# A change to a kernel

A Trainium2 kernel in raw Bass. Each change is traced through the code before it is run; then its result is given, and at the end why.

## The inputs

From the reference program:

~~~python
D_MODEL = 1024
BATCH = 1
SEQ = 512
DEPTH = 2
DEC_BATCH = 8
DEC_SEQ = 1
PAST_LEN = 4096
PAGE_SIZE = 128
CHUNK = 128
A_GROUPS = 4
D_A = D_MODEL // 2
A_GROUP_DIM = D_A // A_GROUPS
D_B = D_MODEL // 2
CONV_B_WIDTH = 3
D_C = D_MODEL // 2
CONV_C_WIDTH = 31
N_BRANCHES = 3
D_BR = D_MODEL // 2
D_IN = 2 * D_A + 3 * D_B + 2 * D_C + N_BRANCHES * D_MODEL
N_KEYS = 128
N_EXPERTS = N_KEYS * N_KEYS
PEER_HEADS = 8
PEER_TOPK = 16
D_KEY = 256
D_KEY_HALF = D_KEY // 2
PEER_BLOCK = 128
EPS = 1e-6
kernel_name = "gated_branch_chunkmlp_shortconv_conformer_peer_decode"
_drawn_inputs = setup_inputs
def setup_inputs(seed: int = 0) -> dict:
    key = jax.random.key(seed)
    ks = jax.random.split(key, 30)
    f32 = jnp.float32
    nrm = lambda k, shape, s: jax.random.normal(k, shape, f32) * s
    return {
        "x_prompt": nrm(ks[0], (BATCH, SEQ, D_MODEL), 1.0),
        "x_sample": nrm(ks[1], (DEC_BATCH, DEC_SEQ, D_MODEL), 1.0),
        "c_prompt": nrm(ks[2], (BATCH, D_MODEL), 1.0),
        "c_sample": nrm(ks[3], (DEC_BATCH, D_MODEL), 1.0),
        "state_conv_b": nrm(ks[4], (DEPTH, DEC_BATCH, CONV_B_WIDTH - 1, D_B), 0.5),
        "state_conv_c": nrm(ks[5], (DEPTH, DEC_BATCH, CONV_C_WIDTH - 1, D_C), 0.5),
        "norm_g": 1.0 + nrm(ks[6], (DEPTH, 2, D_MODEL), 0.1),
        "final_g": 1.0 + nrm(ks[7], (D_MODEL,), 0.1),
        "ada_w": nrm(ks[8], (DEPTH, D_MODEL, 6 * D_MODEL), 0.5 * D_MODEL ** -0.5),
        "ada_b": nrm(ks[9], (DEPTH, 6 * D_MODEL), 0.05),
        "w_in": nrm(ks[10], (DEPTH, D_MODEL, D_IN), D_MODEL ** -0.5),
        "ln_a_g": 1.0 + nrm(ks[11], (DEPTH, D_A), 0.1),
        "ln_a_b": nrm(ks[12], (DEPTH, D_A), 0.1),
        "w_spatial": nrm(ks[13], (DEPTH, A_GROUPS, CHUNK, CHUNK), CHUNK ** -0.5),
        "b_spatial": 1.0 + nrm(ks[14], (DEPTH, A_GROUPS, CHUNK), 0.1),
        "conv_b_w": nrm(ks[15], (DEPTH, CONV_B_WIDTH, D_B), CONV_B_WIDTH ** -0.5),
        "conv_c_w": nrm(ks[16], (DEPTH, CONV_C_WIDTH, D_C), CONV_C_WIDTH ** -0.5),
        "conv_c_b": nrm(ks[17], (DEPTH, D_C), 0.1),
        "ln_c_g": 1.0 + nrm(ks[18], (DEPTH, D_C), 0.1),
        "ln_c_b": nrm(ks[19], (DEPTH, D_C), 0.1),
        "w_branch": nrm(ks[20], (DEPTH, N_BRANCHES, D_BR, D_MODEL), D_BR ** -0.5),
        "w_out": nrm(ks[21], (DEPTH, D_MODEL, D_MODEL), D_MODEL ** -0.5),
        "peer_w_query": nrm(ks[22], (DEPTH, D_MODEL, PEER_HEADS * D_KEY), D_MODEL ** -0.5),
        "peer_sub_keys": nrm(ks[23], (DEPTH, PEER_HEADS, 2, N_KEYS, D_KEY_HALF), D_KEY_HALF ** -0.5),
        "peer_u": nrm(ks[24], (DEPTH, N_EXPERTS, D_MODEL), D_MODEL ** -0.5),
        "peer_v": nrm(ks[25], (DEPTH, N_EXPERTS, D_MODEL), PEER_HEADS ** -0.5),
    }
def setup_inputs(seed=0):
    import zlib
    import numpy as np
    out = dict(_drawn_inputs(seed))
    spreads = {}
    factors = {'b_spatial': 2.833, 'ln_c_g': 2.865, 'ln_c_b': 3.403}
    for name, (base, spread) in spreads.items():
        noise = np.random.default_rng([zlib.crc32(name.encode()), seed]).standard_normal(out[name].shape)
        drawn = base * np.exp(spread * noise) if base else spread * noise
        out[name] = __import__('jax').numpy.asarray(drawn.astype(out[name].dtype))
    for name, factor in factors.items():
        out[name] = (out[name] * factor).astype(out[name].dtype)
    return out
~~~

## The kernel

This version passes the check below. Parts that the changes do not touch are left out, as marked.

~~~python
from contextlib import ExitStack
import concourse.bass as bass
from concourse import mybir
F32 = mybir.dt.float32
F32R = mybir.dt.float32r
U32 = mybir.dt.uint32
ALU = mybir.AluOpType
ACT = mybir.ActivationFunctionType
AX_X = mybir.AxisListType.X
P = 128
D = 1024
KC = D // P
SEQ = 512
NS = 8
T = SEQ + NS
HT = T // 2
H1P = SEQ - HT
NC = 1 + NS
DEPTH = 2
BC = 4
WB, WC = 3, 31
EPS = 1e-6
NMOD = 6 * KC
# ... lines 24 to 28 left out
RT_TOK, RT_N = 98, 4
ROUTED = RT_N + 1
PIECES = 11
GS = 7
# ... lines 33 to 55 left out
assert DEPTH == 2
TILE_STEP = {4 * FIRST_BATCHES + n: at for n, at in enumerate(
    [(0, w) for w in steps_of(OWN_PAIRS + NEXT_PAIRS) + [GAP_2] * KC] + [(1, w) for w in [GAP_1] * 4 + steps_of(LAST_PAIRS) + [GAP_2] * KC])}
assert sorted(TILE_STEP) == list(range(4 * FIRST_BATCHES, NMOD * DEPTH))
AT_GAP_2 = [[g for g in sorted(TILE_STEP) if TILE_STEP[g] == (l, GAP_2)] for l in range(DEPTH)]
assert all(a[0] % 4 == 0 for a in AT_GAP_2)
HELD = KC - 2
# ... lines 63 to 68 stand in the diff
    n = RAW_TILES.index(g)
    return RAW_TILES[n - 2] if n >= 2 else None
def loads_at(l, w):
    return [g for g in RAW_TILES if TILE_STEP[g][0] == l and TILE_STEP.get(before(g)) == (l, w - 1)]
# ... lines 73 to 117 left out
class Steps:
    def __init__(self, eng, sem):
        self.eng, self.sem, self.n = eng, sem, 0
    def do(self, ins):
        ins.then_inc(self.sem, 1)
        self.n += 1
    def settle(self):
        self.eng.wait_ge(self.sem, self.n)
    def link(self, ins):
        self.do(ins)
        self.settle()
    def restart(self):
        if self.n:
            self.settle()
# ... lines 132 to 134 left out
def build(nc, stream, x_t, c_t, final_g, ada_params, params, hist_b, hist_c, sub_keys,
# ... lines 136 to 140 left out
    hid_elems = hid_tok.rearrange("p j t -> (p j t)").unsqueeze(1)
    stream = stream.rearrange("l n p k m -> (l n) p k m")
    with ExitStack() as ctx:
        def sb(stack, name, shape, dt=F32):
            return stack.enter_context(nc.sbuf_tensor(name, shape, dt))
        def sem(name):
            return ctx.enter_context(nc.semaphore(name))
        raw = sb(ctx, "raw", [P, 4, KC, P])
        w_hi = sb(ctx, "w_hi", [P, 4, KC, P], F32R)
        w_lo = sb(ctx, "w_lo", [P, 4, KC, P], F32R)
        a_hi = sb(ctx, "a_hi", [P, KC * T], F32R)
        a_lo = sb(ctx, "a_lo", [P, KC * T], F32R)
        x = sb(ctx, "x", [P, KC, T])
        par = sb(ctx, "par", [P, NPAR])
        ada_par = sb(ctx, "ada_par", [P, DEPTH, NMOD + 2 * KC])
        ada_row = sb(ctx, "ada_row", [P, 512])
        group_sum = sb(ctx, "group_sum", [P, NC])
        cond_silu = sb(ctx, "cond_silu", [P, KC, CW])
        mod = sb(ctx, "mod", [P, NMOD, NC])
        mod_scale = sb(ctx, "mod_scale", [P, 2, KC, NC])
        fin_g = sb(ctx, "fin_g", [P, KC])
        ident = sb(ctx, "ident", [P, P])
# ... lines 163 to 168 stand in the diff
        tmp8 = sb(ctx, "tmp8", [P, NS])
        first = ExitStack()
        cond = sb(first, "cond", [P, KC, NC])
        iota_u = sb(first, "iota_u", [P, P], U32)
# ... lines 173 to 175 left out
        prod_c = sb(samples_c, "prod_c", [P, NS, WC])
# ... lines 177 to 179 left out
        rstd = sb(trunk, "rstd", [P, T])
        merged = sb(trunk, "merged", [P, KC, T])
        glu = sb(trunk, "glu", [P, BC, WC - 1 + SEQ])
        glu_s = sb(trunk, "glu_s", [P, BC, NS, WC])
        ys = sb(trunk, "ys", [P, 3, BC, T])
        taps = ExitStack()
        mix_t = sb(taps, "mix_t", [P, SEQ])
# ... lines 187 to 194 left out
        vs_t = sb(trunk, "vs_t", [P, BC, NS])
# ... lines 196 to 198 left out
        cin = sb(early, "cin", [P, BC, WB - 1 + SEQ])
        cin_s = sb(early, "cin_s", [P, BC, NS, WB])
        prod_s = sb(early, "prod_s", [P, BC, NS, WB])
# ... lines 202 to 213 left out
        rows = sb(peer, "rows", [P, ROWS, D])
        acc_tok = sb(peer, "acc_tok", [P, D])
# ... lines 216 to 221 left out
        tmp64 = hid_pick[:, 0:KC * NS].rearrange("p (d t) -> p d t", d=KC)
# ... lines 223 to 268 left out
        pg = ctx.enter_context(nc.psum_tensor("pg", [P, 2, 2, 512], F32))
        pm = ctx.enter_context(nc.psum_tensor("pm", [P, 4, 512], F32))
# ... lines 271 to 275 left out
        par_in = sem("par_in")
        keys_in = sem("keys_in")
        consts = sem("consts")
        passed = sem("passed")
# ... lines 280 to 286 stand in the diff
        v_prod, v_gelu, v_stats, v_std, v_ready = (sem(n) for n in ("v_prod", "v_gelu", "v_stats", "v_std", "v_ready"))
        trunk_init, mask_done = sem("trunk_init"), sem("mask_done")
        fac_ready, fac_used = sem("fac_ready"), sem("fac_used")
        u_ready = sem("u_ready")
# ... lines 291 to 316 left out
        counts_from_one = [mod_taken, lo_ready, *pg_free, s_prod, s_copied, *hid_out, *g_out, g_free, rt_ready, rt_prod]
# ... lines 318 to 322 left out
        def act_chunk(t, k, h):
            return t[:, k * T + h * HT:k * T + (h + 1) * HT]
        def ring(hi, slot):
            return (w_hi if hi else w_lo)[:, slot]
        def gated_parts(g):
            if g % 2:
                return tuple(t[:, 0:4 * ND].rearrange("p (j t) -> p j t", j=4) for t in (a_hi, a_lo))
            return h_hi0, h_lo0
        def group_in(g):
            return (hid_in2, gate_in2) if g % 3 == 2 else (hid_in01[:, g % 3], gate_in01[:, g % 3])
        def bank(d):
            return pg[:, d // 2, d % 2] if d < 4 else pm[:, d - 4]
        gate_parts = pm[:, :, :].rearrange("p b (t z j) -> p j z (b t)", t=2, z=2)
# ... lines 336 to 341 stand in the diff
            merged[:, :, :].rearrange("p k t -> p (k t)"), ys[:, :, :, :].rearrange("p b c t -> p (b c t)"))), last_first[:, :, :, :]]
        gap_tiles = [t[:, 0:KC * P].rearrange("p (k m) -> p k m", k=KC) for z in range(2) for t in (
            hid_in01[:, z].rearrange("p j t -> p (j t)"), gate_in01[:, z].rearrange("p b x -> p (b x)"))]
        def square_of(j, n):
            if j == 0:
                return sq[:, n, :] if n < 2 else ys[:, 2, n - 2, :] if n < 6 else glu[:, n - 6, 0:T]
            return sq[:, n, :] if n < 2 else merged[:, n - 2, :]
# ... lines 349 to 351 left out
        def ada_bank(b):
            if b < FIRST_BATCHES:
                return pg[:, b // 2, b % 2]
            return pg[:, 1, 0] if in_gap(4 * b) else pm[:, 2 + b % 2]
        PARTS = ((0, 0, HT, 0, HT), (1, 0, H1P, HT, SEQ))
        block = ctx.enter_context(nc.Block())
        @block.sync
        def _(sp):
# ... lines 360 to 373 left out
            for l in range(DEPTH):
                if l == 0:
                    sp.dma_start(fin_g[:, :], final_g).then_inc(fin_in, 16)
# ... lines 377 to 404 left out
        def _(pool):
            own = Steps(pool, own_pool)
            own.do(pool.memset(ident[:, :], 0.0))
            own.do(pool.memset(ones[:, :], 1.0))
            own.do(pool.memset(eps_t[:, :], EPS))
            own.do(pool.memset(cond_silu[:, :, NC:CW], 0.0))
# ... lines 411 to 413 left out
            own.settle()
            own.do(pool.affine_select(out=ident[:, :], in_=ident[:, :], compare_op=ALU.not_equal, fill=1.0,
# ... lines 416 to 418 left out
            own.settle()
            own.link(pool.tensor_tensor(group_sum[:, :], ident[:, 0:NC], ident[:, CW:CW + NC], ALU.add))
            for n in range(2, GROUPS):
                own.link(pool.tensor_tensor(group_sum[:, :], group_sum[:, :], ident[:, n * CW:n * CW + NC], ALU.add))
            pool.sem_inc(consts, 1)
            own.restart()
            for l in range(DEPTH):
# ... lines 426 to 441 left out
                own.settle()
# ... lines 443 to 448 left out
                own.settle()
# ... lines 450 to 452 left out
                pool.dma_start(v_out[bass.ds(l, 1)].rearrange("o s d -> (o s) d"), v_tok[P - NS:P, 4, :]).then_inc(early_out, 16)
                pool.wait_ge(cin_ready, l + 1)
                pool.sem_inc(passed, 1)
                pool.dma_start(hb_p[bass.ds(l, 1)].rearrange("o p c w -> p (o c) w"), cin[:, :, SEQ:SEQ + WB - 1]).then_inc(early_out, 16)
# ... lines 457 to 460 left out
                pool.dma_start(hc_p[bass.ds(l, 1)].rearrange("o p c w -> p (o c) w"), glu[:, :, SEQ:SEQ + WC - 1]).then_inc(late_out, 16)
# ... lines 462 to 464 left out
                pool.wait_ge(a_part, (l + 1) * (2 * KC))
# ... lines 466 to 477 left out
                def one_lo(n):
                    pool.wait_ge(one_hi_ready, l * NSUB + (n + 1))
                    g = g_lo[:, n * GS:(n + 1) * GS].unsqueeze(2).to_broadcast([P, GS, P])
                    own.link(pool.tensor_tensor(one_j[:, n % 2, 1], one_j[:, n % 2, 1].bitcast(F32), g, ALU.mult))
# ... lines 482 to 498 left out
            pool.wait_ge(early_out, DEPTH * 16 * (2 + BC))
            pool.wait_ge(late_out, DEPTH * 16 * (1 + BC))
        @block.scalar
        def _(act):
            own = Steps(act, own_act)
            def split(l, q, k):
                s = k % 4
                act.wait_ge(raw_in[s], (l * RAW_PER_SLOT + q + (1 + k // 4)) * 16)
                act.copy(ring(True, s), raw[:, s]).then_inc(hi_ready, 1)
            def read_product(l, m, g, dst, func, **kw):
                act.wait_ge(prod, l * NM + m)
                for h in range(2):
                    own.do(act.activation(dst(h), pg[:, g % 2, h, 0:HT], func, **kw))
                own.settle()
                act.sem_inc(pg_free[g % 2], 1)
            def square(l, base, n):
                k = n if base else UPDATE_ORDER[n]
                if l and base == 0:
                    act.wait_ge(x_upd, (l - 1) * KC + n + 1)
                    if n == 0:
                        act.wait_ge(x_smp, l)
# ... lines 520 to 527 stand in the diff
                act.wait_ge(ada_used, 4 * (b + 1))
                if b:
                    act.wait_ge(ada_prod, b)
                own.link(act.copy(ada_row[:, :], ada_bank(b)))
                act.sem_inc(ada_row_ready, 1)
# ... lines 533 to 540 left out
            def load_held(l, n):
                act.wait_ge(y_ready, (l + 1) * 3)
                act.sem_inc(passed, 1)
                layer, at = divmod(AT_GAP_2[l][2 + n], NMOD)
                act.dma_start(held_tiles[:, n], stream[layer * (NMOD + NT) + at]).then_inc(held_in, 16)
# ... lines 546 to 549 left out
            def ada_after(l, w):
                for b in batches_at(l, w):
                    ada_rows(b)
            def modulate(l, w):
                shift = 3 * KC * w
                nth = (l * 2 + w) * (KC + 1)
                def prompt(k, n):
# ... lines 557 to 578 stand in the diff
            act.wait_ge(consts, 1)
            own.link(act.activation(cond_silu[:, :, 0:NC], cond[:, :, :], ACT.Silu))
            act.sem_inc(silu_ready, 1)
            own.restart()
            for l in range(DEPTH):
                if l == 0:
# ... lines 585 to 598 stand in the diff
                        square(l, 0, n)
                    act.wait_ge(prod, (l - 1) * NM + (M_ED + NBLK))
                    split(l, 0, 3)
                    std(l, 0, 1.0 / D)
# ... lines 603 to 609 left out
                for t in range(5):
# ... lines 611 to 614 left out
                    own.link(act.activation(v_tok[:, t, :], pm[:, t % 4, :], ACT.Gelu_apprx_tanh))
                    act.sem_inc(v_gelu, 1)
                for k in range(4):
                    split(l, 1, k)
                act.wait_ge(v_stats, l + 1)
                own.link(act.activation(v_rstd[:, :], v_mv[:, :, 1], ACT.Sqrt, bias=eps_t[:, 0:1]))
                act.sem_inc(v_std, 1)
                for c in range(BC):
                    ada_before(l, T_U + c)
                    read_product(l, T_U + c + 1, c, lambda h, c=c: ys[:, 1, c, h * HT:(h + 1) * HT], ACT.Gelu_apprx_tanh)
                    split(l, 2, c)
                    ada_after(l, T_U + c)
                act.sem_inc(u_ready, 1)
                for c in range(BC):
# ... lines 629 to 632 left out
                    read_product(l, n + 1, 0, lambda h, c=c: fac[:, c % 2, h * HT:(h + 1) * HT], ACT.Copy)
                    act.sem_inc(fac_ready, 1)
                    split(l, 1, 8 + 2 * c)
# ... lines 636 to 638 left out
                    split(l, 1, 8 + 2 * c + 1)
                    ada_after(l, n + 1)
                for c in range(BC):
# ... lines 642 to 645 left out
                    read_product(l, n + 1, 0, lambda h, c=c: fac[:, c % 2, h * HT:(h + 1) * HT], ACT.Sigmoid)
                    act.sem_inc(fac_ready, 1)
                    split(l, 1, 16 + 2 * c)
                    if c == 0:
                        act.wait_ge(vt_prod, l + 1)
                        for g in range(BC):
                            own.do(act.copy(vs_t[:, g, :], pm[:, 0, g * P + P - NS:g * P + P]))
                        own.settle()
                        act.sem_inc(vt_ready, 1)
                    act.wait_ge(prod, l * NM + (n + 2))
                    split(l, 1, 16 + 2 * c + 1)
                for c in range(BC):
                    ada_before(l, T_BB + c)
                    act.wait_ge(prod, l * NM + (T_BB + c + 1))
                    split(l, 7, c)
                    ada_after(l, T_BB + c)
                own.restart()
                def merged_hi(ks):
                    for k in ks:
                        act.wait_ge(merged_ready, l * KC + (k + 1))
                        act.copy(a_hi[:, k * T:(k + 1) * T], merged[:, k, :]).then_inc(mhi_ready, 1)
                act.wait_ge(early_out, (l + 1) * (16 * (2 + BC)))
                act.wait_ge(src_ready, l * 3 + 2)
                for b in range(3):
                    for step in range(12):
# ... lines 671 to 673 left out
                        if is_gate:
# ... lines 675 to 678 left out
                            read_product(l, m + 1, m, lambda h, d=d: sig[:, d % 4, h * HT:(h + 1) * HT], ACT.Sigmoid)
# ... lines 680 to 686 left out
                        split(l, 0, n + 4)
# ... lines 688 to 699 left out
                        if b == 1 and step == 11:
                            act.wait_ge(c_sqsum, (l + 1) * BC)
                            for h in range(2):
                                own.do(act.activation(rstd[:, h * HT:(h + 1) * HT], pm[:, 2 + h, 0:HT], ACT.Sqrt,
                                                      bias=eps_t[:, 0:1], scale=1.0 / 512))
                            own.settle()
                            act.sem_inc(c_std, 1)
                        if b == 2 and step == 1:
                            act.wait_ge(c_norm, l + 1)
                            for c in range(BC):
                                own.do(act.activation(ys[:, 2, c, :], ys[:, 2, c, :], ACT.Silu,
                                                      bias=p_("ln_c_b")[:, c:c + 1], scale=p_("ln_c_g")[:, c:c + 1]))
# ... lines 712 to 755 left out
                def split_m(m):
                    act.wait_ge(raw_in[m % 4], (l * RAW_PER_SLOT + (1 + m // 4)) * 16)
                    act.copy(ring(True, m % 4), raw[:, m % 4]).then_inc(hi_ready, 1)
# ... lines 759 to 768 left out
                def take_gates(n):
# ... lines 770 to 773 left out
                    own.link(act.copy(gates_of(n), gate_parts[:, :, 0, 0:GS]))
                    act.sem_inc(gate_hi_taken, 1)
                def one_hi(n):
                    act.wait_ge(one_j_ready, l * NSUB + (n + 1))
                    for t in range(GS):
                        own.do(act.activation(one_j[:, n % 2, 0, t, :], one_j[:, n % 2, 1, t, :].bitcast(F32), ACT.Copy,
                                              scale=g_hi[:, n * GS + t:n * GS + t + 1].bitcast(F32)))
                    own.settle()
# ... lines 782 to 787 left out
                for block in range(FIRST_UP, NBLK):
# ... lines 789 to 794 left out
                    read_product(l, M_EU + block + 1, block, lambda h, s=s: hid[:, s, h * HT:(h + 1) * HT], ACT.Gelu_apprx_tanh)
                    act.sem_inc(hid_ready, 1)
                    split_m(T_EU + 4 + block)
                    if block < G_FROM:
# ... lines 799 to 804 left out
                        if k == PIECES - 1 and t:
                            act.wait_ge(rt_prod, l * RT_N + t + 1)
                            own.link(act.copy(rt[:, :, (t - 1) * RT_TOK:t * RT_TOK],
                                              pm[:, 0, 0:3 * RT_TOK].rearrange("p (c t) -> p c t", c=3)))
                            act.sem_inc(rt_ready, 1)
                        if block == G_FROM - 1:
                            own.link(act.copy(g_hi[:, :], rt[:, 2, :]))
# ... lines 812 to 826 left out
                for block in range(NBLK - 4 if l == DEPTH - 1 else NBLK - 1):
# ... lines 828 to 836 left out
                    if l + 1 < DEPTH and block in (NBLK - 8, NBLK - 4):
# ... lines 838 to 843 left out
            prepare_roots()
            for n in range(KC):
                square(DEPTH, 0, n)
            std(DEPTH, 0, 1.0 / D)
        @block.vector
        def _(dve):
            own = Steps(dve, own_dve)
            tt = dve.tensor_tensor
            def split(l, m, s):
                dve.wait_ge(hi_ready, l * NT + m + 1)
                tt(ring(False, s), raw[:, s], ring(True, s).bitcast(F32), ALU.subtract).then_inc(lo_ready, 1)
            def take(l, m):
                dve.wait_ge(prod, l * NM + m)
            def release(g):
                own.settle()
                dve.sem_inc(pg_free[g % 2], 1)
# ... lines 860 to 901 stand in the diff
                    low(4, 5)
                    low(5, 6)
                    low_samples(7)
                    low(6, 8)
                    low(7, 9)
                    return
                scaled(0)
                scaled_samples()
                shifted_samples()
                scaled(1)
                scaled(2)
                low_samples(2)
                for k in range(KC):
                    low(k, k + 2 if k else 1)
                    if k + 3 < KC:
                        scaled(k + 3)
            def add_square(l, base, n):
# ... lines 919 to 921 left out
                own.link(tt(sum_, sum_, square_of(l * 2 + base, n), ALU.add))
                if n == group[-1]:
                    dve.sem_inc(sq_added, 1)
            def take_ada(b):
                layer, n = divmod(b, BATCHES)
                if b < FIRST_BATCHES:
                    n = FIRST_ORDER[b]
                dve.wait_ge(ada_prod, b + 1)
                own.link(tt(mod[:, 4 * n:4 * n + 4, :], ada_bank(b)[:, 0:4 * NC].rearrange("p (m c) -> p m c", c=NC),
                            spread(ada_par[:, layer, 4 * n:4 * n + 4], NC, 4), ALU.add))
                dve.sem_inc(mod_taken, 1)
            def ada_taken(l, w):
                for b in batches_at(l, w - 2):
                    take_ada(b)
            def scale_of(l, w):
                at = KC + 3 * KC * w
                own.link(dve.tensor_scalar(mod_scale[:, w], mod[:, at:at + KC, :], 1.0, None, ALU.add))
                own.link(tt(mod_scale[:, w], mod_scale[:, w], spread(ada_par[:, l, NMOD + w * KC:NMOD + (w + 1) * KC], NC, KC), ALU.mult))
            dve.wait_ge(consts, 1)
            dve.wait_ge(ada_par_in, 16)
            for l in range(DEPTH):
                if l == 0:
                    for n in range(1, KC):
                        add_square(l, 0, n)
                    take_ada(0)
                    root(0)
                    take_ada(1)
                    scale_of(l, 0)
                else:
                    split(l, 2, 2)
                    split(l, 3, 3)
# ... lines 953 to 962 left out
                for s in range(4):
                    split(l, 4 + s, s)
                dve.wait_ge(v_std, l + 1)
                own.link(dve.reciprocal(v_rstd[:, :], v_rstd[:, :]))
                for c in range(BC):
                    ada_taken(l, T_U + c)
                    for t in ((0, 1), (2, 3), (4,), ())[c]:
                        own.do(dve.tensor_scalar(v_tok[:, t, :], v_tok[:, t, :], v_mv[:, t, 0:1], v_rstd[:, t:t + 1],
                                                 ALU.subtract, ALU.mult))
                    own.settle()
                    if c >= 2:
                        wide = p_(("ln_a_g", "ln_a_b")[c - 2]).unsqueeze(1).to_broadcast([P, 5, 512])
                        own.link(tt(v_tok[:, :, :], v_tok[:, :, :], wide, (ALU.mult, ALU.add)[c - 2]))
                    split(l, T_B + c, c)
                dve.sem_inc(v_ready, 1)
                def times_factor(l, n, c, wide, narrow, w, count):
# ... lines 979 to 981 left out
                    own.do(tt(wide[:, c, w - 1:w - 1 + HT], pg[:, g, 0, 0:HT], fac[:, c % 2, 0:HT], ALU.mult))
                    own.do(tt(wide[:, c, w - 1 + HT:w - 1 + SEQ], pg[:, g, 1, 0:H1P], fac[:, c % 2, HT:SEQ], ALU.mult))
                    own.do(tt(narrow[:, c, :, w - 1], pg[:, g, 1, H1P:HT], fac[:, c % 2, SEQ:T], ALU.mult))
# ... lines 985 to 987 left out
                for c in range(BC):
                    n = T_B + 2 * c
                    split(l, n + 4, 0 if c % 2 == 0 else 2)
# ... lines 991 to 1181 left out
                def route_piece(t, k):
                    n = RT_TOK if t else P
                    at = t - 1 if t else RT_N
# ... lines 1185 to 1249 left out
                def take_gates(n):
                    dve.wait_ge(gate_hi_taken, l * NSUB + (n + 1))
                    to = gates_of(n)
                    own.link(tt(to, gate_parts[:, :, 1, 0:GS], to, ALU.add))
                    dve.sem_inc(g_free, 1)
                def gate_times_hidden(g):
                    hid_of, gate_of = group_in(g)
                    dve.wait_ge(down_in[g % 3], (l * -(-(32 - g % 3) // 3) + g // 3 + 1) * 32)
                    own.link(tt(hid_of.rearrange("p j (b t) -> p j b t", t=GB), hid_of.rearrange("p j (b t) -> p j b t", t=GB),
                                gate_of.rearrange("p b (j t) -> p j b t", t=GB), ALU.mult))
                    dve.sem_inc(gated, 1)
                def gated_lo(g):
                    hi, lo = gated_parts(g)
                    dve.wait_ge(ghi_ready, l * 32 + (g + 1))
                    own.link(tt(lo[:, :, :], group_in(g)[0][:, :, :], hi[:, :, :].bitcast(F32), ALU.subtract))
                    dve.sem_inc(g_ready, 1)
                def add_row(k):
                    v = rows[:, k % ROWS, :]
                    dve.wait_ge(row_in[k % ROWS], row_turns(l, k) * 16)
                    if k == 0:
                        dve.tensor_scalar(acc_tok[:, :], v, coef[:, 0:1], None, ALU.mult).then_inc(row_used, 1)
                    else:
                        dve.wait_ge(row_used, l * PICKS + k + ROWS)
                        dve.scalar_tensor_tensor(out=acc_tok[:, :], in0=v, scalar=coef[:, k:k + 1], in1=acc_tok[:, :],
                                                 op0=ALU.mult, op1=ALU.add).then_inc(row_used, 1)
                def weigh(q):
                    a = slice(q * BATCH, (q + 1) * BATCH)
                    dve.wait_ge(elem_in[q], (l + 1) * (16 * BATCH))
                    own.link(tt(coef[:, a], hid_pick[:, a], gate_tok[:, a], ALU.mult))
                for block in range(FIRST_UP, NBLK):
# ... lines 1280 to 1287 left out
                    split(l, T_EU + 4 + block, block % 4)
                    if block == G_FROM - 1:
                        dve.wait_ge(rt_ready, (l + 1) * RT_N + 1)
                        dve.wait_ge(ghi_of_picks, l + 1)
                        own.link(tt(g_lo[:, :], rt[:, 2, :], g_hi[:, :].bitcast(F32), ALU.subtract))
# ... lines 1293 to 1301 left out
                for block in range(NBLK):
                    g, j = divmod(block, 4)
                    if block + 4 < NBLK:
                        split(l, T_ED + 4 + block, j)
# ... lines 1306 to 1315 left out
                if l + 1 < DEPTH:
                    split(l + 1, 0, 0)
                    split(l + 1, 1, 1)
                    own.do(dve.tensor_scalar(base_v[:, :], base_v[:, :], float((NMOD + NT) * P), None, ALU.add))
                for n, d in enumerate(UPDATE_ORDER):
                    dve.wait_ge(down_done, l * KC + n + 1)
                    dve.scalar_tensor_tensor(out=x[:, d, 0:SEQ], in0=bank(d)[:, 0:SEQ], scalar=mod[:, 5 * KC + d, 0:1],
                                             in1=x[:, d, 0:SEQ], op0=ALU.mult, op1=ALU.add).then_inc(x_upd, 1)
                    if n == 1:
                        dve.wait_ge(smp_prod, l + 1)
                        own.link(tt(tmp64[:, :, :], pm[:, 0, 0:KC * 32].rearrange("p (d t) -> p d t", d=KC)[:, :, 32 - NS:32],
                                    mod[:, 5 * KC:6 * KC, 1:NC], ALU.mult))
                        own.link(tt(x[:, :, SEQ:T], x[:, :, SEQ:T], tmp64[:, :, :], ALU.add))
                        dve.sem_inc(x_smp, 1)
                for n in (4, 6):
                    add_square(l + 1, 0, n)
# ... lines 1332 to 1339 stand in the diff
            def both(outs, w, a, first, last):
                for h in range(2):
                    pe.matmul(outs[h], w[0], a[h][0], start=first, stop=False)
                    pe.matmul(outs[h], w[0], a[h][1], start=False, stop=False)
                for h in range(2):
                    mm = pe.matmul(outs[h], w[1], a[h][0], start=False, stop=last)
                return mm
# ... lines 1347 to 1350 left out
            def chunk(k, h):
                return act_chunk(a_hi, k, h), act_chunk(a_lo, k, h)
            def product(parity, s, rhs, ks=range(KC)):
                outs = [pg[:, parity, h, 0:HT] for h in range(2)]
                for n, k in enumerate(ks):
                    mm = both(outs, (w_hi[:, s, k, :], w_lo[:, s, k, :]), [rhs(n, h) for h in range(2)], n == 0, n == len(ks) - 1)
                mm.then_inc(prod, 1)
            def square_sum(l, base, g):
                groups = sq_groups(l * 2 + base)
                if len(groups[g]) == 1:
                    pe.wait_ge(sq_ready, l * (2 * KC) + (base * KC + groups[g][0] + 1))
# ... lines 1362 to 1370 stand in the diff
                        k = g * (KC // GROUPS) + n
                        mm = pe.matmul(out[g * CW:(g + 1) * CW, :], cond_silu[:, k, :], tile(k),
                                       start=n == 0, stop=n == KC // GROUPS - 1)
                return mm
# ... lines 1375 to 1382 stand in the diff
                for s in range(4):
                    mm = in_groups(ada_bank(g // 4)[:, s * P:(s + 1) * P], lambda k: gap_tiles[s][:, k, :])
                mm.then_inc(ada_used, 4)
            def ada_pair(g):
                b, h = g // 4, g % 4 // 2
                if h == 0:
                    pe.wait_ge(mod_taken, b)
# ... lines 1390 to 1399 left out
            def ada_turn(b):
                pe.wait_ge(ada_row_ready, b + 1)
                pe.sem_inc(passed, 1)
                for s in range(4):
                    mm = pe.matmul(ada_bank(b)[:, s * NC:(s + 1) * NC], ada_row[:, s * P:(s + 1) * P], group_sum[:, :], start=True, stop=True)
                mm.then_inc(ada_prod, 1)
            def ada_step(l, w):
                for b in batches_at(l, w - 1):
                    ada_turn(b)
# ... lines 1409 to 1415 left out
            pe.wait_ge(silu_ready, 1)
            for l in range(DEPTH):
                if l == 0:
# ... lines 1419 to 1425 stand in the diff
                    pe.wait_ge(x_smp, l)
# ... lines 1427 to 1432 stand in the diff
                    hi, lo = w_hi[:, :, k, :], w_lo[:, :, k, :]
                    out = pm[:, t % 4, :]
                    pe.matmul(out, a_hi[:, tok], hi, start=k == 0, stop=False)
# ... lines 1436 to 1442 stand in the diff
                        mm = v_parts(t, k)
                        if k == KC - 1:
                            mm.then_inc(v_prod, 1)
                    if l == 0 and k == 0:
                        ada_turn(3)
                ada_step(l, GAP_1 + 1)
                pe.wait_ge(v_gelu, l * 5 + 1)
                for k in range(KC):
                    mm = v_parts(4, k)
                mm.then_inc(prod, 4)
# ... lines 1453 to 1455 left out
                for w in range(T_U, T_C):
                    weights(l, w)
                    if w == T_U + 1:
                        pe.wait_ge(mod_taken, l * BATCHES + FIRST_BATCHES + (2 if l else 1))
# ... lines 1460 to 1462 left out
                for w in range(T_C, T_BB):
# ... lines 1464 to 1466 left out
                    if w == T_C:
                        pe.wait_ge(v_ready, l + 1)
                        pe.wait_ge(mask_done, l + 1)
                        pe.wait_ge(mod_taken, l * BATCHES + (FIRST_BATCHES + 3) + 1)
                        for g in range(BC):
                            mm = pe.transpose(pm[:, 0, g * P:(g + 1) * P], v_tok[:, 4, g * P:(g + 1) * P], ident[:, :])
                        mm.then_inc(vt_prod, 1)
                        for g in (1, 2, 3):
                            for c in range(4):
                                mm = pe.matmul(pm[:, g, c * P:(c + 1) * P], v_tok[:, c, g * P:(g + 1) * P],
                                               p_("w_s")[:, g * P:(g + 1) * P], start=True, stop=True)
                            mm.then_inc(mix_prod, 1)
                pe.wait_ge(vt_ready, l + 1)
                for c in range(4):
                    mm = pe.matmul(pm[:, 0, c * P:(c + 1) * P], v_tok[:, c, 0:P], p_("w_s")[:, 0:P], start=True, stop=True)
                mm.then_inc(mix_prod, 1)
# ... lines 1483 to 1489 left out
                for b in range(3):
                    for step in range(12):
# ... lines 1492 to 1498 left out
                        else:
# ... lines 1500 to 1502 left out
                            for e in range(2):
# ... lines 1504 to 1506 left out
                                product(g % 2, s, lambda n, h: (y_hi[:, n, h * HT:(h + 1) * HT], y_lo[:, n, h * HT:(h + 1) * HT]),
# ... lines 1508 to 1511 left out
                        if b == 1 and step == 10:
                            pe.wait_ge(conv_ready, l + 1)
                            for c in range(BC):
                                for h in range(2):
                                    mm = pe.matmul(pm[:, h, 0:HT], ones[:, :], ys[:, 2, c, h * HT:(h + 1) * HT], start=c == 0, stop=c == BC - 1)
                            mm.then_inc(c_sum, 1)
                        if b == 1 and step == 11:
                            pe.wait_ge(mod_taken, batches_by(l, T_BR + 23) + 1)
                            for c in range(BC):
                                pe.wait_ge(c_sq, l * BC + (c + 1))
                                for h in range(2):
                                    mm = pe.matmul(pm[:, 2 + h, 0:HT], ones[:, :], sq[:, c % 2, h * HT:(h + 1) * HT], start=c == 0, stop=c == BC - 1)
                                mm.then_inc(c_sqsum, 1)
                for ks in (range(4), range(4, 6), range(6, KC)):
                    for s in range(2):
# ... lines 1527 to 1529 left out
                        for k in ks:
                            pe.wait_ge(mlo_ready, l * KC + k + 1)
                            mm = both([pg[:, s, h, 0:HT] for h in range(2)], (w_hi[:, s, k, :], w_lo[:, s, k, :]),
                                      [chunk(k, h) for h in range(2)], k == 0, k == KC - 1)
                        if ks[-1] == KC - 1:
                            mm.then_inc(prod, 1)
# ... lines 1536 to 1540 left out
                    ada_step(l, T_O + k)
                square_sum(l, 1, 0)
                for g in AT_GAP_2[l][0:4:2]:
                    ada_pair(g)
# ... lines 1545 to 1550 stand in the diff
                    pe.wait_ge(q_ready, l * HP + i * 4 + (s + 1))
                    pe.wait_ge(s_copied, l * HP + i * 4 + (s - 1 if s >= 1 else 0) + 1)
                    k = keys[:, bass.ds(i * 4 + s, 1), :].rearrange("p o n -> p (o n)")
                    b = 2 * (s % 2)
                    for t in range(RT_N):
                        pe.matmul(pm[0:RT_TOK, b, t * P:(t + 1) * P], q_t[:, s % 2, t * RT_TOK:(t + 1) * RT_TOK], k, start=True, stop=True)
                    pe.matmul(pm[:, b + 1, 0:P], q_t[:, s % 2, ND:T], k, start=True, stop=True).then_inc(s_prod, 1)
# ... lines 1558 to 1560 left out
                for k in range(KC):
                    pe.wait_ge(a_part, l * (2 * KC) + KC + k + 1)
                    for s in range(2):
                        mm = both([pg[:, s, h, 0:HT] for h in range(2)], (w_hi[:, s, k, :], w_lo[:, s, k, :]),
                                  [chunk(k, h) for h in range(2)], k == 0, k == KC - 1)
                        if k == KC - 1:
                            mm.then_inc(prod, 1)
                ada_turn(AT_GAP_2[l][4] // 4)
                scores(l, 0, 0)
                pe.wait_ge(mod_taken, batches_by(l, T_EU) + 1)
# ... lines 1571 to 1581 left out
                def gates(l, i, n):
# ... lines 1583 to 1585 left out
                    for t in range(GS):
                        mm = pe.matmul(pm[:, t // 2, t % 2 * 2 * P:(t % 2 + 1) * 2 * P].rearrange("p (z j) -> p z j", z=2),
                                       one_i[:, n % 2, t, :], one_j[:, n % 2, :, t, :], start=True, stop=True)
                    mm.then_inc(g_prod, 1)
                for k in range(FIRST_UP, FIRST_UP + PIECES):
                    up(l, 0, k)
                for i in range(RT_N):
# ... lines 1593 to 1596 left out
                    for c in range(3):
                        mm = pe.transpose(pm[:, 0, c * RT_TOK:(c + 1) * RT_TOK], picked[0:RT_TOK, c, :], ident[0:RT_TOK, 0:RT_TOK])
                    mm.then_inc(rt_prod, 1)
# ... lines 1600 to 1612 left out
                def turn_samples(l):
                    pe.wait_ge(x_upd, l * KC + 1)
                    for d in range(KC):
                        mm = pe.transpose(pm[:, 0, d * 32:(d + 1) * 32], acc_tok[P - 32:P, d * P:(d + 1) * P], ident[P - 32:P, P - 32:P])
                    mm.then_inc(smp_prod, 1)
                def down_block(l, i, j, b, first=False, last=False):
# ... lines 1619 to 1624 left out
                    for d in UPDATE_ORDER:
# ... lines 1626 to 1630 left out
                        mm = pe.matmul(out, w_lo[:, j, d, :], hi[:, j, :], start=False, stop=last)
                        if last:
                            turned_n = SEQ - ND
                            pe.transpose(bank(d)[:, ND:SEQ], acc_tok[0:turned_n, d * P:(d + 1) * P], ident[0:turned_n, 0:turned_n]
                                         ).then_inc(down_done, 1)
                    mm.then_inc(prod, 1)
# ... lines 1637 to 1647 left out
                for b in range(2):
                    for j in range(4):
                        down_block(l, 15, j, b, last=b == 1 and j == 3)
            pe.wait_ge(x_upd, (DEPTH - 1) * KC + 2)
# ... lines 1652 to 1657 stand in the diff
        k, m = w.shape
        return w.reshape(k // P, P, m // P, P).transpose(2, 1, 0, 3)
    def channels(a):
        return np.moveaxis(a.reshape(*a.shape[:-1], -1, P), (-1, -2), (0, 1))
# ... lines 1662 to 1695 left out
    tokens = np.concatenate([i["x_prompt"].reshape(SEQ, D), i["x_sample"].reshape(NS, D)])
# ... lines 1697 to 1707 left out
_OUTS = {
    "y_out": (P, KC, T), "v_out": (DEPTH, NS, 512), "hb_p": (DEPTH, P, BC, WB - 1), "hb_s": (DEPTH, P, BC, NS, WB - 1),
    "hc_p": (DEPTH, P, BC, WC - 1), "hc_s": (DEPTH, P, BC, NS, WC - 1),
}
def kernel(**inputs):
# ... lines 1713 to 1721 left out
    y = np.asarray(r["y_out"]).transpose(2, 1, 0).reshape(T, D)
# ... lines 1723 to 1725 left out
    return (np.ascontiguousarray(y[:SEQ]).reshape(1, SEQ, D), np.ascontiguousarray(y[SEQ:]).reshape(NS, 1, D),
            np.asarray(r["v_out"]).reshape(DEPTH, NS, 1, 512), rows(r["hb_p"])[:, None], rows(r["hb_s"]),
            rows(r["hc_p"])[:, None], rows(r["hc_s"]))
~~~

## The check

Each version is built for the chip and then run in the instruction-level simulator with its race detector on. The run must end, and the outputs must be finite and agree with the reference within bounds. A version can fail by a data race, a semaphore race, a deadlock, NaN or inf, wrong values, a read of memory that it has not written, or a refusal by the build. The simulator fills memory that was never written with NaN and refuses most reads of bytes that still belong to an earlier tile.

## Change 1, to the kernel above

~~~diff
--- before.py
+++ after.py
@@ -63,6 +63,7 @@
 RAW_TILES = [g for g in sorted(TILE_STEP) if TILE_STEP[g][1] != GAP_1 and not any(g in a[2:] for a in AT_GAP_2)]
 GROUPS = 4
 CW = P // GROUPS
+QT, SPREAD = T // GROUPS, 200
 def tiles_at(l, w):
     return [g for g in TILE_STEP if TILE_STEP[g] == (l, w)]
 def before(g):
@@ -163,6 +164,7 @@
         ones = sb(ctx, "ones", [P, P])
         iota_f = sb(ctx, "iota_f", [P, P])
         eps_t = sb(ctx, "eps_t", [P, 1])
+        of_samples = sb(ctx, "of_samples", [P, KC, NS])
         root_of_one = sb(ctx, "root_of_one", [P, 1])
         own_row = sb(ctx, "own_row", [P, 1])
         base_v = sb(ctx, "base_v", [P, 1])
@@ -280,7 +282,8 @@
         silu_ready = sem("silu_ready")
         ada_used, ada_row_ready, ada_prod, mod_taken = (sem(n) for n in ("ada_used", "ada_row_ready", "ada_prod", "mod_taken"))
         sq_ready, sq_added, sq_used = sem("sq_ready"), sem("sq_added"), sem("sq_used")
-        std_ready, nb_ready, hi_of_nb, a_part = (sem(n) for n in ("std_ready", "nb_ready", "hi_of_nb", "a_part"))
+        std_ready, root_made, root_spread = sem("std_ready"), sem("root_made"), sem("root_spread")
+        nb_ready, hi_of_nb, a_part = (sem(n) for n in ("nb_ready", "hi_of_nb", "a_part"))
         hi_ready, lo_ready = sem("hi_ready"), sem("lo_ready")
         prod = sem("prod")
         pg_free = [sem("pg_free0"), sem("pg_free1")]
@@ -336,6 +339,10 @@
         def gates_of(n):
             m, k = divmod(n, GB // GS)
             return gate_buf[:, m % 2, :, k * GS:(k + 1) * GS]
+        def spread_to(nth):
+            return (pm[:, 0:2] if nth % 2 or nth == 2 * DEPTH else pg[:, 0])[:, :, SPREAD:SPREAD + HT]
+        def halves(t):
+            return t.rearrange("p (h t) -> p h t", h=2)
         def samples(t):
             return t[:, :].rearrange("p (k t) -> p k t", k=KC)[:, :, SEQ:T]
         first_tiles = [raw[:, :, :, :], *(t[:, 0:4 * KC * P].rearrange("p (s k m) -> p s k m", s=4, k=KC) for t in (
@@ -520,8 +527,7 @@
                 act.activation(square_of(l * 2 + base, n), x[:, k, :], ACT.Square).then_inc(sq_ready, 1)
             def std(l, base, scale):
                 act.wait_ge(sq_used, sq_sums_by(l * 2 + base, len(sq_groups(l * 2 + base)) - 1))
-                for h in range(2):
-                    act.activation(rstd[:, h * HT:(h + 1) * HT], pm[:, h, 0:HT], ACT.Sqrt, bias=eps_t[:, 0:1], scale=scale).then_inc(std_ready, 1)
+                act.activation(rstd[:, 0:QT], pm[:, 0, 0:QT], ACT.Sqrt, bias=eps_t[:, 0:1], scale=scale).then_inc(std_ready, 1)
             def prepare_roots():
                 act.activation(root_of_one[:, 0:1], ones[:, 0:1], ACT.Sqrt)
             def ada_rows(b):
@@ -557,22 +563,25 @@
                     act.wait_ge(nb_ready, nth + n)
                     act.activation(a_hi[:, k * T:k * T + SEQ], merged[:, k, 0:SEQ], ACT.Identity, bias=mod[:, shift + k, 0:1]
                                    ).then_inc(hi_of_nb, 1)
-                def of_samples(n):
+                def samples_hi(n):
                     act.wait_ge(nb_ready, nth + n)
-                    act.copy(samples(a_hi), merged[:, :, SEQ:T]).then_inc(hi_of_nb, 1)
+                    act.copy(samples(a_hi), of_samples[:, :, :]).then_inc(hi_of_nb, 1)
                 if l == 0 and w == 0:
                     act.wait_ge(mod_taken, FIRST_BATCHES)
-                    for k in range(4):
+                    prompt(0, 1)
+                    split(l, 0, 2)
+                    split(l, 0, 3)
+                    for k in range(1, 4):
                         prompt(k, k + 1)
                     ada_rows(3)
                     act.wait_ge(mod_taken, FIRST_BATCHES + 1)
                     for k in range(4, KC):
                         if k == 6:
-                            of_samples(KC + 1)
+                            samples_hi(KC + 1)
                         prompt(k, k + 1)
                     return
                 prompt(0, 1)
-                of_samples(2)
+                samples_hi(2)
                 for k in range(1, KC):
                     prompt(k, k + 2)
             act.wait_ge(cond_in, 16)
@@ -585,14 +594,15 @@
                     act.wait_ge(x_in, 16)
                     for n in range(KC):
                         square(l, 0, n)
+                    prepare_roots()
                     ada_rows(0)
+                    std(l, 0, 1.0 / D)
                     ada_rows(1)
-                    std(l, 0, 1.0 / D)
-                    for k in range(4):
-                        split(l, 0, k)
+                    ada_rows(2)
                     for g in loads_first(0):
                         load_ada(g)
-                    ada_rows(2)
+                    split(l, 0, 0)
+                    split(l, 0, 1)
                 else:
                     prepare_roots()
                     for n in range(KC):
@@ -860,42 +870,44 @@
             def spread(t, n, size):
                 return t.unsqueeze(2).to_broadcast([t.shape[0], t.shape[1], n])
             def root(nth):
-                for h in range(2):
-                    dve.wait_ge(std_ready, nth * 2 + h + 1)
-                    own.do(dve.reciprocal(rstd[:, h * HT:(h + 1) * HT], rstd[:, h * HT:(h + 1) * HT]))
-                own.settle()
+                dve.wait_ge(std_ready, nth + 1)
+                own.link(dve.reciprocal(rstd[:, 0:QT], rstd[:, 0:QT]))
+                dve.sem_inc(root_made, 1)
             def norm(l, w):
                 at = 3 * KC * w
                 nth = (l * 2 + w) * (KC + 1)
+                roots = spread_to(l * 2 + w)
                 def scaled(k):
-                    dve.scalar_tensor_tensor(out=merged[:, k, 0:SEQ], in0=x[:, k, 0:SEQ], scalar=mod_scale[:, w, k, 0:1],
-                                             in1=rstd[:, 0:SEQ], op0=ALU.mult, op1=ALU.mult).then_inc(nb_ready, 1)
+                    dve.scalar_tensor_tensor(out=halves(merged[:, k, :]), in0=halves(x[:, k, :]), scalar=mod_scale[:, w, k, 0:1],
+                                             in1=roots, op0=ALU.mult, op1=ALU.mult).then_inc(nb_ready, 1)
                 def low(k, n):
                     dve.wait_ge(hi_of_nb, nth + n)
                     dve.scalar_tensor_tensor(out=a_lo[:, k * T:k * T + SEQ], in0=merged[:, k, 0:SEQ], scalar=mod[:, at + k, 0:1],
                                              in1=a_hi[:, k * T:k * T + SEQ].bitcast(F32), op0=ALU.add, op1=ALU.subtract).then_inc(a_part, 1)
-                of_samples = merged[:, :, SEQ:T]
                 def scaled_samples():
-                    own.link(tt(of_samples, x[:, :, SEQ:T], rstd[:, SEQ:T].unsqueeze(1).to_broadcast([P, KC, NS]), ALU.mult))
-                    own.link(tt(of_samples, of_samples, mod_scale[:, w, :, 1:NC], ALU.mult))
+                    own.link(tt(of_samples[:, :, :], x[:, :, SEQ:T], roots[:, 1, H1P:HT].unsqueeze(1).to_broadcast([P, KC, NS]), ALU.mult))
+                    own.link(tt(of_samples[:, :, :], of_samples[:, :, :], mod_scale[:, w, :, 1:NC], ALU.mult))
                 def shifted_samples():
-                    own.link(tt(of_samples, of_samples, mod[:, at:at + KC, 1:NC], ALU.add))
+                    own.link(tt(of_samples[:, :, :], of_samples[:, :, :], mod[:, at:at + KC, 1:NC], ALU.add))
                     dve.sem_inc(nb_ready, 1)
                 def low_samples(n):
                     dve.wait_ge(hi_of_nb, nth + n)
-                    own.link(tt(samples(a_lo), of_samples, samples(a_hi).bitcast(F32), ALU.subtract))
+                    own.link(tt(samples(a_lo), of_samples[:, :, :], samples(a_hi).bitcast(F32), ALU.subtract))
+                dve.wait_ge(root_spread, l * 2 + w + 1)
                 if l == 0 and w == 0:
-                    for k in range(4):
+                    scaled(0)
+                    take_ada(2)
+                    for k in range(1, 4):
                         scaled(k)
-                        if k:
-                            split(l, k - 1, k - 1)
-                    take_ada(2)
-                    scaled(4)
+                    split(l, 0, 0)
+                    split(l, 1, 1)
                     low(0, 1)
+                    split(l, 2, 2)
                     split(l, 3, 3)
                     for k in range(1, 4):
                         low(k, k + 1)
-                        scaled(k + 4)
+                        scaled(k + 3)
+                    scaled(7)
                     scaled_samples()
                     take_ada(3)
                     shifted_samples()
@@ -1332,8 +1344,9 @@
                 own.restart()
             dve.wait_ge(fin_in, 16)
             root(2 * DEPTH)
+            dve.wait_ge(root_spread, 2 * DEPTH + 1)
             for k in range(KC):
-                dve.scalar_tensor_tensor(out=x[:, k, :], in0=x[:, k, :], scalar=fin_g[:, k:k + 1], in1=rstd[:, :],
+                dve.scalar_tensor_tensor(out=halves(x[:, k, :]), in0=halves(x[:, k, :]), scalar=fin_g[:, k:k + 1], in1=spread_to(2 * DEPTH),
                                          op0=ALU.mult, op1=ALU.mult).then_inc(y_fin, 1)
         @block.tensor
         def _(pe):
@@ -1362,9 +1375,16 @@
                 else:
                     pe.wait_ge(sq_added, sq_adds_by(l * 2 + base, g))
                 square = square_of(l * 2 + base, groups[g][0])
-                for h in range(2):
-                    mm = pe.matmul(pm[:, h, 0:HT], ones[:, :], square[:, h * HT:(h + 1) * HT], start=g == 0, stop=g == len(groups) - 1)
+                for n in range(GROUPS):
+                    mm = pe.matmul(pm[n * CW:(n + 1) * CW, 0, 0:QT], ones[:, 0:CW], square[:, n * QT:(n + 1) * QT],
+                                   start=g == 0, stop=g == len(groups) - 1)
                 mm.then_inc(sq_used, 1)
+            def spread_roots(nth):
+                pe.wait_ge(root_made, nth + 1)
+                for n in range(GROUPS):
+                    mm = pe.matmul(spread_to(nth)[:, n // 2, n % 2 * QT:(n % 2 + 1) * QT], ones[n * CW:n * CW + 1, :], rstd[n * CW:n * CW + 1, 0:QT],
+                                   start=True, stop=True)
+                mm.then_inc(root_spread, 1)
             def in_groups(out, tile):
                 for n in range(KC // GROUPS):
                     for g in range(GROUPS):
@@ -1375,8 +1395,6 @@
             def first_ada(b):
                 pe.wait_ge(first_in[b], 16)
                 in_groups(ada_bank(b), lambda k: first_tiles[b][:, :, k, :]).then_inc(ada_used, 4)
-                if b >= 1:
-                    ada_turn(b - 1)
             def ada_gap(g):
                 pe.wait_ge(gap_in, g // NMOD * 64)
                 pe.wait_ge(mod_taken, g // 4)
@@ -1419,7 +1437,11 @@
                     first_ada(0)
                     first_ada(1)
                     square_sum(l, 0, 0)
+                    ada_turn(0)
                     first_ada(2)
+                    ada_turn(1)
+                    spread_roots(0)
+                    ada_turn(2)
                     first_ada(3)
                 else:
                     pe.wait_ge(x_upd, (l - 1) * KC + 2)
@@ -1427,6 +1449,7 @@
                     for g in range(len(sq_groups(l * 2))):
                         square_sum(l, 0, g)
                     ada_step(l, GAP_1)
+                    spread_roots(l * 2)
                 def v_parts(t, k):
                     t0 = t * P if t < 4 else T - P
                     tok = slice(k * T + t0, k * T + t0 + P)
@@ -1436,7 +1459,6 @@
                     pe.matmul(out, a_hi[:, tok], lo, start=False, stop=False)
                     return pe.matmul(out, a_lo[:, tok], hi, start=False, stop=k == KC - 1)
                 weights(l, 3)
-                pe.wait_ge(std_ready, l * 4 + 2)
                 for k in range(KC):
                     pe.wait_ge(a_part, l * (2 * KC) + k + 1)
                     for t in range(4):
@@ -1545,6 +1567,7 @@
                 square_sum(l, 1, 1)
                 for g in AT_GAP_2[l][4:8:2]:
                     ada_pair(g)
+                spread_roots(l * 2 + 1)
                 ada_turn(AT_GAP_2[l][0] // 4)
                 def scores(l, i, s):
                     pe.wait_ge(keys_in, (l + 1) * 16)
@@ -1652,6 +1675,7 @@
             pe.wait_ge(x_smp, DEPTH)
             for g in range(len(sq_groups(DEPTH * 2))):
                 square_sum(DEPTH, 0, g)
+            spread_roots(2 * DEPTH)
 def _lay_out(i, np):
     L = DEPTH
     def tiles(w):
~~~

### Trace

1. The diff, hunk by hunk:
   - Constants: QT = 520//4 = 130, SPREAD = 200.
   - New SBUF `of_samples` [P,8,8], 256 B per partition.
   - New semaphores `root_made` and `root_spread`.
   - `spread_to(nth)` is `pg[:,0]` for nth 0 and 2, and `pm[:,0:2]` for nth 1, 3 and 4, columns 200:460. `halves` views 520 columns as 2 x 260.
   - `std` becomes one activation over `pm[:,0,0:130]` into `rstd[:,0:130]`, with one `std_ready` increment.
   - `modulate` reads `of_samples`; splits 2 and 3 move behind `prompt(0,1)`.
   - ACT prologue order becomes rows(0), std, rows(1), rows(2), loads, split 0, split 1.
   - DVE `root` covers 130 columns and increments `root_made`. `norm` waits on `root_spread` and reads the roots from PSUM; takes and splits are reordered.
   - The final scaling reads `spread_to(4)`.
   - PE `square_sum` becomes four column groups in pm bank 0. `spread_roots` is new, the `ada_turn` calls move, and a `std_ready` wait before `v_parts` goes away.

2. Square sums: group n writes `pm[32n:32n+32, 0, 0:130]` from tokens 130n to 130n+129. n=0 covers 0..129 and n=3 covers 390..519. Each group owns its own quadrant, so by the Trainium skill page on PSUM the four `start` flags clear separate zero regions. All 128 partitions of columns 0:130 are written before `std` reads them behind `sq_used`. This closes.

3. Geometry of the spread. n=0 goes to half 0, columns 200:330; n=1 to half 0, 330:460; n=3 to half 1, 330:460. Token 512 is row 96, column 122, which lands in half 1 at 130+122 = 252 = H1P. `roots[:,1,H1P:HT]` therefore holds the eight samples. The end, 460, stays under 512. Operands are `ones[32n:32n+1,:]` and `rstd[32n:32n+1,0:130]`, both F32 with legal start partitions. `scalar_tensor_tensor` has one PSUM tensor input, which is legal for VectorE.

4. Semaphore counts. `std_ready` rises once for each nth 0..4 and `root` waits for nth+1. `root_made` and `root_spread` follow the same count; `norm` waits for l*2+w+1 and the end for 5. The removed wait for l*4+2 would have been wrong under the new count. Its job was to keep `v_parts` off pm banks still read by `std`; `a_part` now does that through std, root, spread and low. This closes.

5. Layer 0 deadlock check. ACT rows(2) needs `ada_used` 12 (first_ada(2)) and `ada_prod` 2 (ada_turn(1)). PE ada_turn(1) needs rows(1), which follows std, which needs square_sum, already issued. DVE take_ada(2) needs ada_turn(2), which needs rows(2), issued before the splits. ACT then waits `mod_taken` 4, which with the count from one means takes 0, 1 and 2. DVE split(0) and split(1) need `hi_ready` 1 and 2, issued before `modulate`. Splits 2 and 3 need `prompt(0,1)`, fed by scaled(0). ada_turn(3) comes in v_parts k=0, before anything needs the fourth take. No cycle appears.

6. `nb_ready` in layer 0: scaled(0..3), then 4, 5, 6 in the loop, then 7, gives 8; shifted_samples gives 9 = KC+1, which `samples_hi(KC+1)` wants. The other norms keep 1, then samples as 2, then k+2. `of_samples` is written by `scaled_samples` before any read. `scaled` now also writes merged columns 512:520, but no printed line of the modulation still reads samples there. This closes.

7. Is anyone in `pg[:,0]` when `spread_roots(0)` writes it? For b < FIRST_BATCHES, `ada_bank(0)` is `pg[:,0,0]` and `ada_bank(1)` is `pg[:,0,1]`. PE order is: `ada_turn(0)`, `first_ada(2)`, `ada_turn(1)`, `spread_roots(0)`. DVE order is: `take_ada(0)`, `root(0)`, `take_ada(1)`, `scale_of`. The spread's only wait is `pe.wait_ge(root_made, nth + 1)`, and `root_made` is raised inside `root(0)`, before `take_ada(1)`. take_ada(0) is thus ordered ahead of the spread; take_ada(1) is not.

8. The timing follows from the waits. take_ada(1) opens with `dve.wait_ge(ada_prod, b + 1)`, value 2, raised when `ada_turn(1)` completes. ACT runs std before rows(1), so the root is normally made by then and `spread_roots(0)` follows directly on PE. DVE reads `pg[:,0,1]` columns 0:36 on 128 partitions while PE n=2 and n=3 write the same bank at columns 200:460. The bytes are disjoint. The Trainium skill page on PSUM says a TensorE write and a VectorE read of one bank and quadrant collide whatever the columns. No `mod_taken` wait stands between them.

9. Inside one spread, n=0 (row group 0) and n=1 (row group 32) write the same bank and all quadrants back to back, and n=2 and n=3 do likewise. The same page says writes of different row tiles into one bank × quadrant also collide, and software must keep them apart; only queue order stands here. This recurs at all five spreads.

10. Other spreads against other engines. nth 2: the `bank(0)` and `bank(1)` updates precede root on DVE's queue, whose reciprocal waits for sums of the updated x. nth 1 and 3: pm banks 0 and 1 are last read by std, and the printed `ada_turn` follows the spread; scores come after all `a_part`. nth 4 follows std as well. `v_parts` at w=0 touches only pm while DVE reads pg. ada_turn(3) writes `pg[:,1,1]`, another bank.

11. `norm(l,1)` now waits for PE past `ada_pair` of four more tiles. Its `mod_taken` wait of b asks only for batches up to b-2. Its load waits are left out, so nothing is concluded from them.

12. Weighing. Arithmetic, counts and the prologue's waits hold. The first place met is the first spread: bank `pg[:,0,1]` has a PE write and the DVE read of take_ada(1) with no order between them, likely overlapping on the natural schedule; the row-tile pairs add a second bank conflict. The forecast is a PSUM bank conflict. The doubt is whether the detector judges by bank or by bytes, for the columns are disjoint and the values would then come out right.

Verdict before the run: it fails with a data race (chance of passing: 40 in 100).

### Result

The version failed with a data race.

~~~text
PsumBankConflict: PSUM bank conflict (core 0): PE WRITE(pg) and the earlier PE WRITE(pg) both use PSUM bank 0, partitions 0-31, and nothing orders them: the earlier instruction is PE instruction #37 and engine PE is only synchronized with PE instructions through #24. PSUM collision: two Tensor Engine matmuls from different row tiles (stationary operands at SBUF partitions 0 and 32, tiling mode 32x128) write the same PSUM bank quadrant (partitions 0-127 and 0-127) without ordering. The PE array runs different row tiles of one tiling mode concurrently; on trn2 this is NRT error 1004 (PSUM_COLLISION) at 4 or more fp32 columns per matmul and silently wrong sums at 1-2 columns.
Prior Instruction I-18852 :  PE Matmult wait:S[root_made]>=1 out=[dt.float32@pg_set+200:[[2048, 128], [1, 130]]] in=[dt.float32@rstd_set:[[520, 1], [1, 130]], dt.float32@ones_set:[[128, 1], [1, 128]]] start_tensor_calc=True stop_tensor_calc=True tile_size=(32, 128) tile_position=(0, 0) 
Current Instruction I-18853 :  PE Matmult out=[dt.float32@pg_set+330:[[2048, 128], [1, 130]]] in=[dt.float32@rstd_set+16640:[[520, 1], [1, 130]], dt.float32@ones_set+4096:[[128, 1], [1, 128]]] start_tensor_calc=True stop_tensor_calc=True tile_size=(32, 128) tile_position=(32, 0) 
~~~

## Trying a fix

Step 9 found this: I-18852 is n=0 and I-18853 n=1 of `spread_roots(0)`, row tiles 0 and 32, both in PSUM bank 0. A completion wait must separate all four writes. Steps 7 and 8's `take_ada(1)` read needs `mod_taken` 3, counted from one.

~~~diff
--- before.py
+++ after.py
@@ -894,5 +894,5 @@
                     dve.wait_ge(hi_of_nb, nth + n)
                     own.link(tt(samples(a_lo), of_samples[:, :, :], samples(a_hi).bitcast(F32), ALU.subtract))
-                dve.wait_ge(root_spread, l * 2 + w + 1)
+                dve.wait_ge(root_spread, (l * 2 + w + 1) * GROUPS)
                 if l == 0 and w == 0:
                     scaled(0)
@@ -1345,5 +1345,5 @@
             dve.wait_ge(fin_in, 16)
             root(2 * DEPTH)
-            dve.wait_ge(root_spread, 2 * DEPTH + 1)
+            dve.wait_ge(root_spread, (2 * DEPTH + 1) * GROUPS)
             for k in range(KC):
                 dve.scalar_tensor_tensor(out=halves(x[:, k, :]), in0=halves(x[:, k, :]), scalar=fin_g[:, k:k + 1], in1=spread_to(2 * DEPTH),
@@ -1383,7 +1383,8 @@
                 pe.wait_ge(root_made, nth + 1)
                 for n in range(GROUPS):
-                    mm = pe.matmul(spread_to(nth)[:, n // 2, n % 2 * QT:(n % 2 + 1) * QT], ones[n * CW:n * CW + 1, :], rstd[n * CW:n * CW + 1, 0:QT],
-                                   start=True, stop=True)
-                mm.then_inc(root_spread, 1)
+                    if n:
+                        pe.wait_ge(root_spread, nth * GROUPS + n)
+                    pe.matmul(spread_to(nth)[:, n // 2, n % 2 * QT:(n % 2 + 1) * QT], ones[n * CW:n * CW + 1, :], rstd[n * CW:n * CW + 1, 0:QT],
+                              start=True, stop=True).then_inc(root_spread, 1)
             def in_groups(out, tile):
                 for n in range(KC // GROUPS):
@@ -1441,4 +1442,5 @@
                     first_ada(2)
                     ada_turn(1)
+                    pe.wait_ge(mod_taken, 3)
                     spread_roots(0)
                     ada_turn(2)
~~~

Each spread matmul now completes before the next row tile writes, and DVE waits for four increments per spread, twenty in all. The `mod_taken` wait cannot close a cycle: `take_ada(1)` needs only `ada_turn(1)`, issued earlier on PE, and precedes DVE's wait on `root_spread`. The remaining risk is another fault hidden in left-out lines, such as a reader of the sample columns of `merged`, or of a bank at spreads 1 to 4. Chance of passing: 80 in 100.

The patched version passed the check.

The run confirms that completion waits between the row tiles clear the message; the patched version was not run on a chip. It cures the fault with more order than needed. "must separate all four writes" is false: only n=0 with n=1, and n=2 with n=3, share a bank, so the wait at n=2 gives up an allowed overlap of n=1 and n=2. The `mod_taken` wait was not tested alone.

## Why change 1 failed

The deciding rule is in the Trainium skill page on PSUM: two TensorE writes from different row tiles of one tiling mode must not be in one bank and quadrant at once, whatever their columns, and software has to order them. Before the change no such pair arose here: `square_sum` contracted over all 128 partitions, and the reciprocal in `rstd` was read from SBUF with no spread at all.

A chip would be harmed. The same page measured error 1004 for such writes at four or more columns, and these have 130. Not run on a chip.

The trace in hindsight. Step 9 decided it. Step 12 is false in "The first place met is the first spread: bank `pg[:,0,1]` has a PE write and the DVE read": the first pair met is PE against PE in `pg[:,0,0]`, issued before the spread's own writes to `pg[:,0,1]`. Steps 7 and 8 describe a further unordered pair that the message does not report; the patched version orders it with `mod_taken` 3. The doubt over bank or bytes is settled for two row tiles: columns 200:330 and 330:460 were refused. For PE against DVE the runs leave it open. Step 10 is false in "pm banks 0 and 1 are last read by std": the changed `std` reads only `pm[:, 0, 0:QT]`, so it is no reader of bank 1; this did not affect the result. Step 11 left its question open, since the load waits are left out.

To carry over. When matmuls of one tiling mode whose operands lie in different row tiles are added, as here with single rows at partitions 0, 32, 64 and 96, check whether two of them write one PSUM bank quadrant; by the skill page, TensorE queue order does not separate different row tiles of one tiling mode, even at disjoint columns.
